# A change to a kernel

A Trainium2 kernel in Tile. Each change is traced through the code before it is run; then its result is given, and at the end why.

## The inputs

From the reference program:

~~~python
D_MODEL = 2048
BATCH = 1
SEQ = 512
DEPTH = 1
CHUNK = 64
Q_BLOCK = 128
D_SSM = D_MODEL // 2
SSD_HEADDIM = 64
SSD_HEADS = D_SSM // SSD_HEADDIM
SSD_GROUPS = 2
SSD_STATE = 128
SSD_CONV = 4
SSD_CONV_DIM = D_SSM + 2 * SSD_GROUPS * SSD_STATE
MLA_V = 128
MLA_HEADS = (D_MODEL - D_SSM) // MLA_V
MLA_NOPE = 128
MLA_ROPE = 64
MLA_Q_RANK = 512
MLA_KV_RANK = 256
ROPE_THETA = 10000.0
D_IN_PROJ = D_SSM + SSD_CONV_DIM + SSD_HEADS + MLA_Q_RANK + MLA_KV_RANK + MLA_ROPE
D_FF = 5632
FFN_CONV = 3
PLE_DIM = 256
NORM_EPS = 1e-6
kernel_name = "hybrid_ssd_mla_convffn_ple_block"
~~~

The reference program's inputs, by name, type and shape:

~~~text
x: float32 [1, 512, 2048]
p: float32 [1, 1, 512, 256]
positions: int32 [1, 512]
mix_norm_w: float32 [1, 2048]
w_in: float32 [1, 2048, 3408]
conv_w: float32 [1, 4, 1536]
conv_b: float32 [1, 1536]
dt_bias: float32 [1, 16]
a_log: float32 [1, 16]
d_skip: float32 [1, 16]
ssd_norm_w: float32 [1, 1024]
q_a_norm_w: float32 [1, 512]
w_q_b: float32 [1, 512, 1536]
kv_a_norm_w: float32 [1, 256]
w_kv_b: float32 [1, 256, 2048]
w_out: float32 [1, 2048, 2048]
ffn_norm_w: float32 [1, 2048]
w_ffn_up: float32 [1, 2048, 11264]
ffn_conv_w: float32 [1, 3, 11264]
ffn_conv_b: float32 [1, 11264]
w_ffn_down: float32 [1, 5632, 2048]
ple_norm_w: float32 [1, 2048]
w_ple_gate: float32 [1, 2048, 2048]
b_ple_gate: float32 [1, 2048]
w_ple_proj: float32 [1, 256, 2048]
ple_post_norm_w: float32 [1, 2048]
final_norm_w: float32 [2048]
~~~

## The kernel

This version passes the check below. Parts that the changes do not touch are left out, as marked.

~~~python
import math
from contextlib import ExitStack
import concourse.bass as bass
import concourse.tile as tile
from concourse import mybir
from concourse._compat import with_exitstack
F32 = mybir.dt.float32
F32R = mybir.dt.float32r
F16 = mybir.dt.float16
BF16 = mybir.dt.bfloat16
F8 = mybir.dt.float8e4
I32 = mybir.dt.int32
AF = mybir.ActivationFunctionType
ALU = mybir.AluOpType
AX = mybir.AxisListType
P = 128
S = 512
NT = S // P
DM = 2048
KT = DM // P
D_SSM = 1024
NH = 16
HD = 64
CH = 64
NST = 128
QR = 512
KVR = 256
MH = 8
NOPE = 128
ROPE = 64
VD = 128
DFF = 5632
PLE = 256
EPS = 1e-6
SCALE = 1.0 / math.sqrt(NOPE + ROPE)
BIG = 3.0e38
EXPO = 0x7F800000
XMAX = 45.26
PI = 3.1415925
RND = 12582912.0
# ... lines 41 to 46 left out
_LAYOUT = [
# ... lines 48 to 53 left out
_OFF = {}
# ... lines 55 to 58 left out
NCONST = _o
NEARLY = 128 + 16 + 4
@with_exitstack
def block_kernel(ctx, tc, ins, out, dbg=None, stop=None):
    nc = tc.nc
    PS = bass.MemoryType.PSUM
# ... lines 65 to 68 left out
    cpool = ctx.enter_context(tc.tile_pool(name="cpool", bufs=1))
    small = ctx.enter_context(tc.tile_pool(name="small", bufs=1))
    wpool = ctx.enter_context(tc.tile_pool(name="wpool", bufs=1))
    spool = ctx.enter_context(tc.tile_pool(name="spool", bufs=57))
    dpool = ctx.enter_context(tc.tile_pool(name="dpool", bufs=1, space=bass.MemoryType.DRAM))
    ph1, php = ctx.enter_context(ExitStack()), ctx.enter_context(ExitStack())
    banks = [php.enter_context(tc.tile_pool(name="psum", bufs=8, space=PS))]
    cnt = [0]
    def nm(s):
        cnt[0] += 1
        return f"{s}_{cnt[0]}"
    def slot(name, dt=F32, shape=(512,)):
        return spool.tile([P, *shape], dt, tag="s", name=nm(name))
    def bank(name):
        return banks[0].tile([P, 512], F32, tag="ps", name=nm(name))
    def tiny(name, w=4, bufs=6):
        return small.tile([P, w], F32, tag=f"t{w}_{bufs}", name=nm(name), bufs=bufs)
    def D(name, ap):
        if dbg is not None:
            dbg(nc, name, ap)
    cst = cpool.tile([P, NCONST], F32, name="cst")
    nc.scalar.dma_start(cst[:, :NEARLY], consts[:, :NEARLY])
    def C(name, a=0, b=None):
        o, w = _OFF[name]
        return cst[:, o + a:o + (w if b is None else b)]
    ident = C("ident")
    onesr = cpool.tile([P, P], F32R, name="onesr")
    nc.vector.memset(onesr.bitcast(F32), 1.0)
    ones = onesr.bitcast(F32)
    def shaped(t, shape):
        if len(shape) == 2:
            return t[:, :shape[0] * shape[1]].rearrange("p (a b) -> p a b", a=shape[0])
        return t[:, :shape[0]]
    def wload(src, shape):
        raw = wpool.tile([P, 1024], F32, tag="raw", name=nm("raw"), bufs=6)
        v = shaped(raw, shape)
        nc.sync.dma_start(v, src)
        return v
    def wparts(shape):
        hi = wpool.tile([P, 1024], F32R, tag="hi", name=nm("whi"), bufs=3)
        lo = wpool.tile([P, 1024], F32R, tag="lo", name=nm("wlo"), bufs=3)
        return shaped(hi, shape), shaped(lo, shape)
    def wsplit(src, shape):
        raw = wload(src, shape)
        hi, lo = wparts(shape)
        nc.scalar.copy(hi, raw)
        nc.vector.tensor_tensor(lo, raw, hi.bitcast(F32), ALU.subtract)
        return hi, lo
    def wunit(w, k0, nk, c0, ncol):
        return wsplit(w[k0 * P:(k0 + nk) * P, c0:c0 + ncol].rearrange("(k p) c -> p k c", p=P),
                      (nk, ncol))
    class Stream:
        def __init__(self, specs):
            self.specs, self.i = specs, 0
            self.nxt = wunit(*specs[0])
        def get(self):
            cur = self.nxt
            self.i += 1
            self.nxt = wunit(*self.specs[self.i]) if self.i < len(self.specs) else None
            return cur
    def acc3(ps, a, b, first, last):
        nc.tensor.matmul(ps, a[0], b[0], start=first, stop=False)
        nc.tensor.matmul(ps, a[0], b[1], start=False, stop=False)
        nc.tensor.matmul(ps, a[1], b[0], start=False, stop=last)
    def cols(w, k, m):
        return w[0][:, k, m * P:(m + 1) * P], w[1][:, k, m * P:(m + 1) * P]
    def split(src, name, new=None):
        hi = (new or slot)(name + "h", F32R)
        lo = (new or slot)(name + "l", F32R)
        nc.scalar.copy(hi, src)
        nc.vector.tensor_tensor(lo, src, hi.bitcast(F32), ALU.subtract)
        return hi, lo
    def split_gain(src, g, name):
        hi = slot(name + "h", F32R)
        lo = slot(name + "l", F32R)
        nc.scalar.activation(hi, src, AF.Copy, scale=g)
        nc.vector.scalar_tensor_tensor(lo, src, g, hi.bitcast(F32), ALU.mult, ALU.subtract)
        return hi, lo
    class SumSq:
        def __init__(self, name):
            self.name, self.n, self.acc, self.last = name, 0, None, None
        def add(self, src, apart=False):
            sq = slot(self.name + "sq")
            nc.scalar.activation(sq, src, AF.Square)
            if self.n == 0:
                self.acc = sq
            elif apart:
                self.last = sq
            else:
                nc.gpsimd.tensor_tensor(self.acc, self.acc, sq, ALU.add)
            self.n += 1
        def tok(self, dim):
            ps = bank(self.name + "ss")
            for t in range(NT):
                vs = [self.acc] if self.last is None else [self.acc, self.last]
                for i, v in enumerate(vs):
                    nc.tensor.matmul(ps[:, t:t + 1], v[:, t * P:(t + 1) * P], ones[:, 0:1],
                                     start=i == 0, stop=i == len(vs) - 1)
            ms = tiny("ms")
            nc.vector.tensor_scalar(ms, ps[:, :NT], 1.0 / dim, EPS, ALU.mult, ALU.add)
            self.rt = tiny("rt")
            nc.gpsimd.tensor_tensor(self.rt, ms, C("mhalf"), ALU.pow)
            return self.rt
        def diag(self):
            hi = small.tile([P, NT], F32R, tag="rth", name=nm("rth"), bufs=2)
            lo = tiny("rtl")
            nc.vector.tensor_copy(hi, self.rt)
            nc.vector.tensor_tensor(lo, self.rt, hi.bitcast(F32), ALU.subtract)
            self.dg = []
            for v in (hi.bitcast(F32), lo):
                d = slot("dg", F32R)
                nc.vector.tensor_tensor(d.rearrange("p (t q) -> p t q", t=NT),
                                        ident.unsqueeze(1).to_broadcast([P, NT, P]),
                                        v.unsqueeze(2).to_broadcast([P, NT, P]), ALU.mult)
                self.dg.append(d)
        def bcast(self):
            pb = bank(self.name + "bc")
            for i in range(2):
                nc.tensor.matmul(pb, onesr, self.dg[i], start=i == 0, stop=i == 1)
            rb = slot(self.name + "rb")
            nc.scalar.copy(rb, pb)
            return rb
    onesb = cpool.tile([P, P], BF16, name="onesb")
    nc.vector.memset(onesb, 1.0)
    junk = cpool.tile([P, 1024], F8, name="junk")
    ncol = [0]
    def scale_sum(st16, *more):
        if len(banks) == 1:
            b, o = bank("tot"), 0
        else:
            b, o = banks[1], ncol[0]
            ncol[0] += 1 + len(more)
        for i, v in enumerate((st16, *more)):
            nc.tensor.matmul(b[:, o + i:o + i + 1], onesb, v, start=True, stop=True)
        return [b[:, o + i:o + i + 1] for i in range(1 + len(more))]
    def scale_of(tot, f):
        t = small.tile([P, 1], F32, tag="sct", name=nm("sct"), bufs=4)
        p = small.tile([P, 1], F32, tag="scp", name=nm("scp"), bufs=12)
        q = small.tile([P, 1], F32, tag="scq", name=nm("scq"), bufs=8)
        nc.vector.tensor_scalar(t, tot, f, 1e-30, ALU.mult, ALU.max)
        nc.vector.tensor_scalar(p.bitcast(I32), t.bitcast(I32), EXPO, None, ALU.bitwise_and)
        nc.vector.tensor_scalar(q.bitcast(I32), t.bitcast(I32), EXPO, EXPO, ALU.bitwise_and, ALU.bitwise_xor)
        return p, q
    def stat16(st):
        s16 = small.tile([P, 1], BF16, tag="st16", name=nm("st16"), bufs=4)
        with nc.allow_low_precision("a bound, used for a power of two"):
            nc.vector.reduce_sum(s16, st, AX.X)
        return s16
    def pair16(src, q, new=None):
        w = src.shape[1]
        t = slot("h16", F16, (2, 512))
        nc.scalar.activation(t[:, 0], src, AF.Copy, scale=q)
        nc.vector.scalar_tensor_tensor(t[:, 1], src, q, t[:, 0], ALU.mult, ALU.subtract)
        return t[:, 0], t[:, 1]
    def drive(main, filler):
        debt = 0.0
        for wait in main:
            debt += wait
            while debt > 0.0 and filler is not None:
                d = next(filler, None)
                if d is None:
                    filler = None
                else:
                    debt -= d
    xd = dpool.tile([KT, P, S], F32, name="xd")
    ext = ph1.enter_context(tc.tile_pool(name="ext1", bufs=1))
    def eslot(name, dt=F32):
        return ext.tile([P, 512], dt, tag="e", name=nm(name), bufs=8)
# ... lines 237 to 247 left out
    def prep_x(kt):
        if kt == 0:
            xr[0] = shaped(wpool.tile([P, 1024], F32, tag="raw", name=nm("raw"), bufs=6), (NT, 256))
            for i in range(2):
                nc.sync.dma_start(xr[0][:, :, i * P:(i + 1) * P],
                                  x[:, i * P:(i + 1) * P].rearrange("(t p) f -> p t f", p=P))
        elif kt % 2 == 0:
            xr[0] = wload(x[:, kt * P:(kt + 2) * P].rearrange("(t p) f -> p t f", p=P), (NT, 256))
        pt = bank("xt")
# ... lines 257 to 263 left out
    def prep_w(kt):
        raw = wload(w_in[kt * P:(kt + 1) * P, 2560:3408], (848,))
        hi, lo = wparts((848,))
        for a, b, o in (((0, 256, 16), (256, 832, 16)) if kt == 0 else ((0, 832, 16),)) + ((832, 848, -832),):
            nc.scalar.copy(hi[:, a:b], raw[:, a + o:b + o])
            nc.vector.tensor_tensor(lo[:, a:b], raw[:, a + o:b + o], hi[:, a:b].bitcast(F32), ALU.subtract)
        wA.append((hi, lo))
# ... lines 271 to 331 left out
    xs = ext.tile([P, 8, S], F32, tag="big", name="xs", bufs=1)
# ... lines 333 to 399 left out
    def rotate(dst, src, rows, co, si):
        tmp = slot("rt")
        for b0 in range(0, rows, 64):
            nc.vector.tensor_tensor(tmp[b0:b0 + 32], src[b0 + 32:b0 + 64], si[b0 + 32:b0 + 64], ALU.mult)
            nc.vector.tensor_tensor(tmp[b0 + 32:b0 + 64], src[b0:b0 + 32], si[b0:b0 + 32], ALU.mult)
        nc.vector.tensor_tensor(dst[:rows], src[:rows], co[:rows], ALU.mult)
        nc.vector.tensor_tensor(dst[:rows], dst[:rows], tmp[:rows], ALU.add)
    A = {}
# ... lines 408 to 430 left out
    def mla_split():
        A["kg"] = [split_gain(kva[j], C("kvag", j, j + 1), "kg") for j in range(2)]
        yield 0.0
        A["qg"] = [split_gain(qa[j], C("qag", j, j + 1), "qg") for j in range(4)]
        yield 3.0
# ... lines 436 to 441 left out
    dtt = small.tile([P, 4, 64], F32, name="dtt")
    cda = small.tile([P, 8, 16], F32, name="cda")
    dtt = small.tile([P, NT, 64], F32, name="dtt")
    cda = small.tile([P, NT, 16], F32, name="cda")
    adh = small.tile([P, NT, 16], F32R, name="adh")
    adl = small.tile([P, NT, 16], F32, name="adl")
    strictr = cpool.tile([P, P], F32R, name="strictr")
# ... lines 449 to 462 left out
    def h3(t, h=8):
        return t.rearrange("p (h d) -> p h d", h=h)
    def ssd_group(g):
        G = {}
# ... lines 467 to 469 left out
        def seg_a(q):
# ... lines 471 to 492 left out
            bt = v["bt"] = small.tile([P, P], F32, tag="bt", name=nm("bt"), bufs=2)
            nc.scalar.copy(bt, pb[:, :P])
            cbm = v["cbm"] = small.tile([P, P], F32, tag="cbm", name=nm("cbm"), bufs=2)
# ... lines 496 to 618 left out
    def mla_pair(hp):
# ... lines 620 to 702 left out
        def transposes(i):
            for kb in range(NT):
# ... lines 705 to 713 left out
                else:
                    pf = small.tile([P, P], F32, tag="pf", name=nm("pf"), bufs=2)
                    nc.scalar.copy(pf, pt[:, cs])
                    pt_parts[i, kb] = pf
        def values(i):
# ... lines 719 to 729 left out
            if j == 0:
                ym[0] = ext.tile([P, 8, S], F32R, tag="big", name="ymh", bufs=1)
# ... lines 732 to 754 left out
                             u == 1 and k == 3)
                if u == 1:
                    for m in range(2):
                        j = cu * 2 + m
                        if xT[j] is None:
                            xT[j] = slot("xT")
                            nc.sync.dma_start(xT[j], xd[j])
                        nc.vector.tensor_tensor(xT[j], ps[m], xT[j], ALU.add)
                        done(j)
                yield 5.2
    def w_out_specs(half):
        return [(w_out, half * 8 + u * 4, 4, cu * 256, 256) for cu in range(8) for u in range(2)]
    pnd = dpool.tile([NT, 4, P, 512], F32, name="pnd")
    prs = small.tile([P, NT], F32, name="prs")
    class Proj:
        def __init__(self):
            praw = wload(p.rearrange("(t p) f -> p t f", p=P), (NT, 256))
            self.pp = []
            for k in range(2):
                pt = bank("ppt")
                for t in range(NT):
                    nc.tensor.transpose(pt[:, t * P:(t + 1) * P], praw[:, t, k * P:(k + 1) * P], ident)
                self.pp.append(split(pt, "pT"))
            self.raw, self.w = [], []
        def load(self, nb):
            self.raw.append(wload(w_proj[:, nb * 512:(nb + 1) * 512].rearrange("(k p) c -> p k c", p=P), (2, 512)))
        def split(self, nb):
            hi, lo = wparts((2, 512))
            nc.scalar.copy(hi, self.raw[nb])
            nc.vector.tensor_tensor(lo, self.raw[nb], hi.bitcast(F32), ALU.subtract)
            self.w.append((hi, lo))
        def mm(self, nb, *ts):
            w = self.w[nb]
            for t in ts:
                a = slice(t * P, (t + 1) * P)
                ps = bank("pp")
                for k in range(2):
                    acc3(ps, (self.pp[k][0][:, a], self.pp[k][1][:, a]), (w[0][:, k], w[1][:, k]),
                         k == 0, k == 1)
                pr = slot("prj")
                nc.scalar.copy(pr, ps)
                nc.gpsimd.dma_start(pnd[t, nb], pr)
    pss = small.tile([P, NT, 4], F32, name="pss")
    pload = {}
    def proj_load(t, nb, new):
        pload[t, nb] = new("prj")
        nc.sync.dma_start(pload[t, nb], pnd[t, nb])
    def proj_square(t, nb):
        nc.scalar.activation(junk[:, :512], pload[t, nb], AF.Square, accum_out=pss[:, t, nb:nb + 1], saturate=False)
    def proj_norm():
        ms = tiny("ms")
        nc.vector.reduce_sum(ms, pss, AX.X)
        nc.vector.tensor_scalar(ms, ms, 1.0 / DM, EPS, ALU.mult, ALU.add)
        nc.gpsimd.tensor_tensor(prs, ms, C("mhalf"), ALU.pow)
    def chain(*gens):
        for g in gens:
            yield from g
    def mla():
        for hp in range(4):
            yield from mla_pair(hp)
    main = mla()
    gn = gate_norm(1)
    next(gn)
    next(main)
    next(gn)
    next(main)
    next(gn)
    fill = w_out_gen(0, Stream(w_out_specs(0)), lambda j: None)
    drive(main, fill)
    for _ in fill:
        pass
    n1 = SumSq("n1")
    xg = [None] * KT
    def gain_hi(j):
        xg[j] = slot("xgh", F32R), slot("xgl", F32R)
        nc.scalar.activation(xg[j][0], xT[j], AF.Copy, scale=C("pleg", j, j + 1))
        n2.add(xT[j])
    def gain_lo(j):
        nc.vector.scalar_tensor_tensor(xg[j][1], xT[j], C("pleg", j, j + 1), xg[j][0].bitcast(F32),
                                       ALU.mult, ALU.subtract)
    NCK = DFF // 512
    class Scaled:
        def __init__(self, specs):
            self.specs, self.loaded, self.seen, self.summed, self.parted, self.done = specs, 0, 0, 0, 0, 0
            self.raw, self.sum, self.parts, self.p, self.q = {}, {}, {}, {}, {}
            self.st, self.st16, self.st16old, self.tot = {}, {}, {}, {}
            self.size = {}
            for sp in specs:
                self.size[sp[5]] = self.size.get(sp[5], 0) + 1
        def load(self, upto):
            while self.loaded < min(upto, len(self.specs)):
                i = self.loaded
                w, k0, nk, c0, ncol, g, blocks = self.specs[i]
                if i and i % 7 == 0:
                    r = ext2.tile([P, 1024], F32, tag="raw", name=nm("raw"), bufs=1)
                else:
                    r = wpool.tile([P, 1024], F32, tag="raw", name=nm("raw"), bufs=6)
                self.raw[i] = r
                nc.sync.dma_start(shaped(r, (nk, ncol)),
                                  w[k0 * P:(k0 + nk) * P, c0:c0 + ncol].rearrange("(k p) c -> p k c", p=P))
                self.loaded += 1
        def look(self, upto):
            while self.seen < min(upto, self.loaded):
                i = self.seen
                g = self.specs[i][5]
                if g not in self.st:
                    self.st[g] = [small.tile([P, 4], F32, tag="wst", name=nm("wst"), bufs=4), 0]
                st = self.st[g]
                nc.scalar.activation(junk, self.raw[i], AF.Abs, accum_out=st[0][:, st[1]:st[1] + 1],
                                     saturate=False)
                st[1] += 1
                self.seen += 1
        def stat(self):
            for g in [g for g, st in self.st.items() if st[1] == self.size[g]]:
                st, n = self.st.pop(g)
                self.st16[g] = stat16(st[:, :n])
        def early(self):
            self.st16old.update(self.st16)
            self.st16 = {}
        def total(self):
            if self.st16old:
                self.tot.update(zip(self.st16old, scale_sum(*self.st16old.values())))
                self.st16old = {}
        def scale(self):
            for g in list(self.tot):
                self.p[g], self.q[g] = scale_of(self.tot.pop(g), 2.0 ** -13)
        def sums(self, upto):
            while self.summed < min(upto, self.loaded):
                i = self.summed
                if self.specs[i][6]:
                    r = self.raw[i].rearrange("p (a b c) -> p a b c", a=2, b=4)
                    t = self.sum[i] = ext2.tile([P, 4, 2, P], F32, tag="sum", name=nm("sum"), bufs=3)
                    e = nc.gpsimd.tensor_tensor
                    e(t[:, 0], r[:, :, 0], r[:, :, 2], ALU.add)
                    e(t[:, 1], t[:, 0], r[:, :, 1], ALU.subtract)
                    e(t[:, 2], r[:, :, 1], r[:, :, 0], ALU.subtract)
                    e(t[:, 3], r[:, :, 3], t[:, 1], ALU.subtract)
                self.summed += 1
        def two(self, src, q, tag):
            n = 1
            for d in src.shape[1:]:
                n *= d
            t = wpool.tile([P, 2, n], F16, tag=tag, name=nm("w16"), bufs=3)
            v = [t[:, i] if len(src.shape) == 2 else t[:, i].rearrange("p (a b) -> p a b", a=src.shape[1])
                 for i in range(2)]
            nc.scalar.activation(v[0], src, AF.Copy, scale=q)
            nc.vector.scalar_tensor_tensor(v[1], src, q, v[0], ALU.mult, ALU.subtract)
            return t
        def split(self, upto):
            while self.parted < min(upto, len(self.specs)) and self.specs[self.parted][5] in self.q:
                i = self.parted
                r, q = self.raw.pop(i), self.q[self.specs[i][5]]
                if self.specs[i][6]:
                    a = self.two(r.rearrange("p (a b) -> p a b", a=2)[:, :, P:], q, "hi")
                    b = self.two(self.sum.pop(i).rearrange("p s a b -> p (s a b)"), q, "lo")
                    self.parts[i] = (a.rearrange("p s (a b c) -> p s a b c", a=2, b=3),
                                     b.rearrange("p s (i a c) -> p s a i c", i=4, a=2))
                else:
                    self.parts[i] = self.two(r, q, "hi")
                self.parted += 1
        def step(self):
            i = self.done
            self.early()
            self.stat()
            for f in first.pop(i, []):
                f()
            self.split(i + 3)
            self.load(i + 10)
            if i:
                self.look(i + 9)
            self.sums(i + 5)
            for f in agenda.pop(i, []):
                f()
            self.done += 1
            return self.parts.pop(i), self.specs[i][5]
        def mid(self):
            self.total()
            self.scale()
    first, agenda = {}, {}
    def plan(d, k, f):
        d.setdefault(fw.done + k - 1, []).append(f)
    PLAIN = 4
    def up_specs(c, gi):
        h, part = gi // 2, gi % 2
        return [(w_up, u * 4, 4, part * DFF + c * 512 + h * 256, 256, ("u", c, gi), c > 0 or gi >= PLAIN)
                for u in range(4)]
    def down_specs(c, cu):
        return [(w_down, c * 4, 4, cu * 256, 256, ("d", c, cu // 2), False)]
    work = []
    for c in range(NCK):
        for gi in range(4):
            work.append(("u", c, gi))
            d = (c - 2, 3) if gi == 0 else (c - 1, gi - 1)
            if d[0] >= 0:
                work.append(("d", *d))
    work += [("d", NCK - 2, 3)] + [("d", NCK - 1, i) for i in range(4)]
    fspecs = []
    for kind, c, i in work:
        if kind == "u":
            fspecs += up_specs(c, i)
        else:
            fspecs += down_specs(c, 2 * i) + down_specs(c, 2 * i + 1)
    fw = Scaled(fspecs)
    gst = tiny("gst", 1, 1)
    nc.vector.tensor_reduce(gst, C("ffng"), AX.X, ALU.max, apply_absolute_value=True)
    gp, gq = scale_of(scale_sum(stat16(gst))[0], 4 * XMAX * 2.0 ** -13)
    gs = small.tile([P, KT], F32, name="gs")
    nc.vector.tensor_scalar(gs, C("ffng"), gq, None, ALU.mult)
    cup = small.tile([P, 1], F32, name="cup")
    nc.vector.tensor_scalar(cup, gp, 0.25, None, ALU.mult)
    proj = None
    n = 0
    for _ in w_out_gen(1, Stream(w_out_specs(1)), lambda j: n1.add(xT[j], j == KT - 1)):
        n += 1
        if n == 2:
            proj = Proj()
        elif n == 6:
            fw.load(3)
        elif n in (8, 9, 10):
            fw.look(n - 7)
        elif n == 11:
            proj.load(0)
            proj.split(0)
        elif n == 13:
            fw.load(4)
            fw.look(4)
            fw.stat()
        elif n == 15:
            fw.st16old, fw.st16 = fw.st16, {}
            fw.mid()
            proj.load(1)
    D("x1", xT[5])
    xz, x0, x1, x3, x2 = {}, {}, {}, {}, {}
    lo_, hi_ = slice(0, 256), slice(256, 512)
    def two_parts(t, a, src, b):
        nc.scalar.copy(t[:, 0, a], src[:, b])
        nc.vector.tensor_tensor(t[:, 1, a], src[:, b], t[:, 0, a], ALU.subtract)
    def prep_norm(j):
        xz[j] = slot("z")
        nc.vector.scalar_tensor_tensor(xz[j], xT[j], gs[:, j:j + 1], rb1, ALU.mult, ALU.mult)
    def prep_a(j):
        if j + 2 < KT:
            prep_norm(j + 2)
        t = (x0, x1)[j % 2][j // 2] = slot("x16", F16, (2, 512))
        two_parts(t, slice(0, 512), xz[j], slice(0, 512))
    def prep_sums(kp):
        z0, z1 = xz[2 * kp], xz[2 * kp + 1]
        e = nc.gpsimd.tensor_tensor
        e(z0[:, lo_], z0[:, hi_], z0[:, lo_], ALU.subtract)
        e(z0[:, hi_], z1[:, hi_], z0[:, hi_], ALU.subtract)
        e(z1[:, hi_], z1[:, hi_], z0[:, lo_], ALU.subtract)
        e(z1[:, lo_], z1[:, hi_], z1[:, lo_], ALU.subtract)
    def prep_b(kp):
        x3[kp] = slot("x16", F16, (2, 512))
        two_parts(x3[kp], slice(0, 512), xz.pop(2 * kp), slice(0, 512))
        if kp % 2 == 0:
            x2[kp] = slot("x16", F16, (2, 512))
        two_parts(x2[kp // 2 * 2], (lo_, hi_)[kp % 2], xz[2 * kp + 1], hi_)
    def prep_c(kp):
        two_parts(x0[kp], hi_, xz.pop(2 * kp + 1), lo_)
    def blocks(kp):
        def v(t, c):
            return t[:, 0, c], t[:, 1, c]
        return (v(x0[kp], lo_), v(x1[kp], lo_), v(x1[kp], hi_), v(x3[kp], lo_),
                v(x2[kp // 2 * 2], (lo_, hi_)[kp % 2]), v(x3[kp], hi_), v(x0[kp], hi_))
    feed = ctx.enter_context(ExitStack())
    feed.enter_context(tc.manual_schedule())
    ph1.close()
    ph2 = ctx.enter_context(ExitStack())
    ext2 = ph2.enter_context(tc.tile_pool(name="ext2", bufs=1))
    proj.load(2)
    proj.mm(0, 0, 1)
    proj.split(1)
    proj.load(3)
    n1.tok(DM)
    n1.diag()
    proj.mm(0, 2, 3)
    proj.split(2)
    rb1 = n1.bcast()
    fw.load(5)
    prep_norm(0)
    prep_norm(1)
    for t in range(NT):
        prep_a(t)
        proj.mm(1, t)
    proj.split(3)
    fw.load(6)
    for t in range(NT):
        prep_a(4 + t)
        proj.mm(2, t)
    fw.split(1)
    fw.load(8)
    for t in range(NT):
        proj.mm(3, t)
    php.close()
    banks[0] = ctx.enter_context(tc.tile_pool(name="psum2", bufs=7, space=PS))
    psumt = ctx.enter_context(tc.tile_pool(name="psumt", bufs=1, space=PS))
    banks.append(psumt.tile([P, 512], F32, name="tots"))
    def fslot(name, dt=F32):
        return ext2.tile([P, 512], dt, tag="f", name=nm(name), bufs=3)
    def blocks_mm(q, parts, u):
        a, b = parts
        for p in range(2):
            b11, b21, b22, t1, t2, t3, t4 = blocks(u * 2 + p)
            a11, a22, a12 = [(a[:, 0, p, i], a[:, 1, p, i]) for i in range(3)]
            B = [(b[:, 0, p, i], b[:, 1, p, i]) for i in range(4)]
            for bank_, half, wt, xx in (
                    (0, 0, a12, b21), (0, 1, B[1], t2), (1, 0, a11, b11), (1, 1, a22, t4),
                    (2, 0, B[0], t1), (2, 1, B[3], b22), (3, 0, B[2], t3)):
                ps = q[bank_][:, half * 256:half * 256 + 256]
                st0, sp0 = u == 0 and p == 0, u == 3 and p == 1
                for i, (wi, xi) in enumerate(((0, 0), (0, 1), (1, 0))):
                    nc.tensor.matmul(ps, wt[wi], xx[xi], start=st0 and i == 0 and half == 0,
                                     stop=sp0 and i == 2, skip_group_check=True)
            if p == 0:
                fw.mid()
    def plain_mm(q, parts, u):
        w = parts.rearrange("p s (k c) -> p s k c", c=256)
        for k in range(4):
            x = (x0, x1)[k % 2][u * 2 + k // 2]
            for m in range(2):
                acc3(q[m], cols((w[:, 0], w[:, 1]), k, m), (x[:, 0], x[:, 1]), u + k == 0, u + k == 6)
            if k == 1:
                fw.mid()
    def blocks_out(q, e):
        p1, u2 = e[:, 0], e[:, 4]
        tt = nc.vector.tensor_tensor
        def halves(t):
            return t.rearrange("p (a b) -> p a b", a=2)
        tt(e[:, 2::2], halves(q[0]), p1.unsqueeze(1).to_broadcast([P, 2, 256]), ALU.add)
        tt(e[:, 3], q[2][:, :256], u2, ALU.add)
        tt(e[:, 1], q[3][:, :256], u2, ALU.add)
        tt(e[:, 0], e[:, 1], q[1][:, 256:], ALU.subtract)
        tt(e[:, 1:4:2], halves(q[2]), e[:, 1:4:2], ALU.add)
    squares = [(t, nb) for t in range(NT) for nb in range(4)]
    class Up:
        def __init__(self, c):
            self.c, self.gv, self.gate, self.parts = c, [None] * 4, [None] * 2, []
            self.st = small.tile([P, 4], F32, tag="gst", name=nm("gst"), bufs=2)
        def group(self, gi):
            h, part = gi // 2, gi % 2
            plain = self.c == 0 and gi < PLAIN
            q = [bank("pu") for _ in range(2 if plain else 4)]
            for u in range(4):
                n = gi * 4 + u
                if self.c == 0:
                    if n == 2:
                        for kp in (7, 0, 1, 2, 3, 4, 5, 6):
                            plan(agenda, 1, lambda kp=kp: prep_sums(kp))
                    if n == 0:
                        for j in range(8, 12):
                            plan(agenda, 1, lambda j=j: (prep_a(j), fw.look(j - 3)))
                    if n == 1:
                        plan(first, 1, fw.early)
                        for j in range(12, 16):
                            plan(agenda, 1, lambda j=j: prep_a(j))
                    if 8 <= n < 12:
                        plan(agenda, 1, lambda kp=n * 2 - 16: (prep_b(kp), prep_b(kp + 1)))
                if 15 <= self.c * 16 + n < 19:
                    plan(agenda, 1, lambda kp=(self.c * 16 + n - 15) * 2: (prep_c(kp), prep_c(kp + 1)))
                parts, g = fw.step()
                (plain_mm if plain else blocks_mm)(q, parts, u)
            t = part * 44 + self.c * 4 + h * 2
            taps, o = [], []
            e = None if plain else ext2.tile([P, 5, 256], F32, tag="e", name=nm("e"), bufs=2)
            us = q if plain else [e.rearrange("p a b -> p (a b)")[:, m * 512:m * 512 + 512] for m in range(2)]
            final = self.c == NCK - 1 and gi == 3
            def out():
                taps.append(small.tile([P, 6], F32, tag="taps", name=nm("taps"), bufs=3))
                nc.vector.tensor_scalar(taps[0], C("fcw", t * 3, t * 3 + 6), fw.p[g], cup, ALU.mult, ALU.mult)
                if not plain:
                    blocks_out(q, e)
            def tap(d, m):
                nc.vector.scalar_tensor_tensor(o[m][:, d:], us[m][:, :S - d], taps[0][:, m * 3 + 2 - d:m * 3 + 3 - d],
                                               o[m][:, d:], ALU.mult, ALU.add)
            def conv0():
                for m in range(2):
                    o.append((fslot if part else slot)("o"))
                    nc.scalar.activation(o[m], us[m], AF.Identity, scale=taps[0][:, m * 3 + 2:m * 3 + 3],
                                         bias=C("fcb", t + m, t + m + 1))
            def conv1():
                for m in range(2):
                    tap(1, m)
                    if plain or final:
                        tap(2, m)
            def conv2():
                for m in range(2):
                    if not plain and not final:
                        nc.scalar.activation(us[m], us[m], AF.Copy, scale=taps[0][:, m * 3:m * 3 + 1])
            def conv3():
                for m in range(2):
                    if not plain and not final:
                        nc.gpsimd.tensor_tensor(o[m][:, 2:], o[m][:, 2:], us[m][:, :S - 2], ALU.add)
                    if part:
                        (nc.vector if final else nc.gpsimd).tensor_tensor(self.gate[m], self.gate[m], o[m], ALU.mult)
            def done():
                for m in range(2):
                    if part == 0:
                        nc.scalar.activation(o[m], o[m], AF.Silu)
                    else:
                        i = h * 2 + m
                        self.gv[i] = self.gate[m]
                        nc.scalar.activation(junk[:, :512], self.gv[i], AF.Abs, accum_out=self.st[:, i:i + 1],
                                             saturate=False)
                if part == 0:
                    self.gate = o
            if not plain:
                plan(first, 1, lambda: nc.scalar.copy(e[:, 0], q[1][:, :256]))
            w = ((1, 1, 2, 2, 2, 2) if final else (1, 1, 2, 3, 3, 4) if plain else
                 (1, 2, 3, 4, 5, 6) if self.c == 0 else (1, 2, 3, 4, 5, 6))
            for k, f in zip(w, (out, conv0, conv1, conv2, conv3, done)):
                plan(first if f is out and (self.c, gi) == (1, 0) else agenda, k, f)
            if squares and self.c > 1:
                t_nb = squares.pop(0)
                plan(agenda, 2, lambda: proj_load(*t_nb, fslot))
                plan(agenda, 4, lambda: proj_square(*t_nb))
                if not squares:
                    plan(agenda, 4, proj_norm)
            if gi == 3:
                a, b, c = (3, 4, 4) if final else (7, 8, 8) if self.c == 0 else (7, 9, 10)
                plan(first, a, self.stat)
                plan(agenda, b, lambda: self.pair(0))
                plan(agenda, c, lambda: self.pair(2))
        def stat(self):
            fw.st16old[self] = stat16(self.st)
        def pair(self, a):
            self.parts += [pair16(v, fw.q[self]) for v in self.gv[a:a + 2]]
    n2 = SumSq("n2")
    def ffn_down(up, cu, inv):
        w, g = fw.step()
        w = w.rearrange("p s (k c) -> p s k c", c=256)
        if cu % 2 == 0:
            inv = small.tile([P, 1], F32, tag="inv", name=nm("inv"), bufs=3)
            nc.vector.tensor_scalar(inv, fw.p[g], fw.p[up], 0.25, ALU.mult, ALU.mult)
        pss = [bank("pn"), bank("pn")]
        for m in range(2):
            for k in range(4):
                acc3(pss[m], cols((w[:, 0], w[:, 1]), k, m), up.parts[k], k == 0, k == 3)
            if m == 0:
                fw.mid()
        for m in range(2):
            j = cu * 2 + m
            nc.vector.scalar_tensor_tensor(xT[j], pss[m], inv, xT[j], ALU.mult, ALU.add)
            if up.c == NCK - 1:
                plan(agenda, 1, lambda j=j: gain_hi(j))
                plan(agenda, 2, lambda j=j: gain_lo(j))
        return inv
    ups = {}
    for kind, c, i in work:
        if kind == "u":
            if i == 0:
                ups[c] = Up(c)
            ups[c].group(i)
        else:
            if c == NCK - 1 and i == 3:
                st = Stream([(w_gate, u * 2, 2, nb * 512, 512) for nb in range(4) for u in range(8)])
            inv = ffn_down(ups[c], 2 * i, None)
            ffn_down(ups[c], 2 * i + 1, inv)
    for k in sorted(agenda):
        for f in agenda.pop(k):
            f()
    D("x2", xT[5])
    feed.close()
    ph2.close()
    ext3 = ctx.enter_context(tc.tile_pool(name="ext3", bufs=1))
    bcs = []
    for name in ("ple_post_norm_w", "b_ple_gate", "final_norm_w"):
        b = ext3.tile([P, DM], F32, name=name)
        nc.sync.dma_start(b, ins[name][0:1, :].to_broadcast([P, DM]))
        bcs.append(b)
    pwb, bgb, fwb = bcs
    fss = small.tile([P, NT, 4], F32, name="fss")
    fms = small.tile([P, NT], F32, name="fms")
    xk, pn = {}, {}
    def x_back(nb, t):
        px = bank("pxt")
        for j in range(4):
            nc.tensor.transpose(px[:, j * P:(j + 1) * P], xT[nb * 4 + j][:, t * P:(t + 1) * P], ident)
        xk[t, nb] = slot("xk")
        nc.scalar.copy(xk[t, nb], px)
    def embed(nb, t):
        cs = slice(nb * 512, (nb + 1) * 512)
        pn[t, nb] = slot("pn")
        nc.sync.dma_start(pn[t, nb], pnd[t, nb])
        nc.vector.scalar_tensor_tensor(pn[t, nb], pn[t, nb], prs[:, t:t + 1], pwb[:, cs], ALU.mult, ALU.mult)
    rt2 = [None]
    gts = {}
    def gate_a(t, nb, ps):
        gt = gts[t, nb] = ext3.tile([P, 512], F32, tag="gt", name=nm("gt"), bufs=4)
        nc.vector.scalar_tensor_tensor(gt, ps, rt2[0][:, t:t + 1], bgb[:, nb * 512:(nb + 1) * 512],
                                       ALU.mult, ALU.add)
        nc.scalar.activation(gt, gt, AF.Sigmoid)
    def gate_b(t, nb):
        cs = slice(nb * 512, (nb + 1) * 512)
        gt, o = gts[t, nb], pn[t, nb]
        nc.vector.tensor_tensor(o, gt, o, ALU.mult)
        nc.vector.tensor_tensor(o, xk[t, nb], o, ALU.add)
        nc.scalar.activation(gt, o, AF.Square, accum_out=fss[:, t, nb:nb + 1])
        if nb < 3:
            nc.gpsimd.tensor_tensor(o, o, fwb[:, cs], ALU.mult)
        if nb == 2:
            nc.vector.reduce_sum(fms[:, t:t + 1], fss[:, t, :3], AX.X)
            nc.vector.tensor_scalar(fms[:, t:t + 1], fms[:, t:t + 1], 1.0 / DM, EPS, ALU.mult, ALU.add)
    frs = {}
    def final_a(t):
        ms = tiny("fm", 1, 4)
        nc.vector.tensor_scalar(ms, fss[:, t, 3:4], 1.0 / DM, fms[:, t:t + 1], ALU.mult, ALU.add)
        frs[t] = tiny("fr", 1, 4)
        nc.gpsimd.tensor_tensor(frs[t], ms, C("mhalf", 0, 1), ALU.pow)
    def final_b(t, nb):
        cs = slice(nb * 512, (nb + 1) * 512)
        o, fr = pn[t, nb], frs[t]
        if nb == 3:
            nc.vector.scalar_tensor_tensor(o, o, fr, fwb[:, cs], ALU.mult, ALU.mult)
        elif nb == 2 and t == NT - 1:
            nc.vector.tensor_scalar(o, o, fr, None, ALU.mult)
        else:
            nc.scalar.activation(o, o, AF.Copy, scale=fr)
        (nc.scalar if nb == 1 and t == NT - 1 else nc.sync).dma_start(out[t * P:(t + 1) * P, cs], o)
    def gate_mm(ps, t, w, kt):
        ts = slice(t * P, (t + 1) * P)
        acc3(ps, (xg[kt][0][:, ts], xg[kt][1][:, ts]), (w[0][:, kt % 2], w[1][:, kt % 2]),
             kt == 0, kt == KT - 1)
    for nb in range(4):
        ps = [bank("pg") for _ in range(NT)]
        late = 3 if nb == 3 else 0
        for u in range(8 - late):
            w = st.get()
            for k in range(2):
                for t in range(NT):
                    gate_mm(ps[t], t, w, u * 2 + k)
            if nb == 0 and u >= 1 and u <= 4:
                for t in range(NT):
                    x_back(u - 1, t)
            if nb == 0 and u == 5:
                rt2[0] = n2.tok(DM)
            if u == 4:
                for t in range(NT):
                    embed(nb, t)
        if late:
            ws = [st.get() for _ in range(late)]
            with tc.manual_schedule():
                for t in range(NT):
                    for i, w in enumerate(ws):
                        for k in range(2):
                            gate_mm(ps[t], t, w, (8 - late + i) * 2 + k)
                    gate_a(t, nb, ps[t])
                    if t > 0:
                        for i in (3, 0, 1):
                            final_b(t - 1, i)
                    gate_b(t, nb)
                    if t > 0:
                        final_b(t - 1, 2)
                    final_a(t)
                for i in (2, 0, 1, 3):
                    final_b(NT - 1, i)
        else:
            for t in range(NT):
                gate_a(t, nb, ps[t])
            for t in range(NT):
                gate_b(t, nb)
_INV_FREQ = [
    1.0, 0.7498942017555237, 0.5623413324356079, 0.4216965138912201,
    0.3162277638912201, 0.23713737726211548, 0.17782793939113617, 0.1333521455526352,
    0.10000000149011612, 0.0749894231557846, 0.05623413249850273, 0.04216964915394783,
    0.03162277489900589, 0.023713737726211548, 0.017782794311642647, 0.013335213996469975,
    0.009999999776482582, 0.007498942315578461, 0.005623413249850273, 0.0042169648222625256,
    0.003162277629598975, 0.0023713738191872835, 0.0017782794311642647, 0.0013335214462131262,
    0.0010000000474974513, 0.0007498941849917173, 0.000562341301701963, 0.0004216965171508491,
    0.0003162277571391314, 0.00023713737027719617, 0.00017782794020604342, 0.0001333521504420787,
]
_W = ["w_in", "w_q_b", "w_kv_b", "w_out", "w_ffn_up", "w_ffn_down", "w_ple_gate", "w_ple_proj"]
def _arrays(inputs):
    import numpy as np
    a = {k: np.ascontiguousarray(v) for k, v in inputs.items()}
    f = np.float32
    def cols(v):
        return v.reshape(-1, P).T
    def pad(v):
        o = np.zeros((P, v.shape[1]), f)
        o[:v.shape[0]] = v
        return o
    i, j = np.arange(P)[:, None], np.arange(P)[None, :]
    fr = np.array(_INV_FREQ, f)
    parts = {
        "ident": np.eye(P, dtype=f),
        "ones": np.ones((P, P), f),
        "mhalf": np.full((P, 4), -0.5, f),
        "strict": (i > j).astype(f),
        "tri": (i <= j).astype(f),
        "minmask": np.where((i < CH) & (j >= CH), -BIG, BIG).astype(f),
        "freq": np.tile(fr, 4)[:, None],
        "sgn": np.where((np.arange(P) % 64) < 32, 1.0, -1.0).astype(f)[:, None],
        "mixg": cols(a["mix_norm_w"]), "ffng": cols(a["ffn_norm_w"]), "pleg": cols(a["ple_norm_w"]),
        "qag": cols(a["q_a_norm_w"]), "kvag": cols(a["kv_a_norm_w"]), "ssdg": cols(a["ssd_norm_w"]),
        "convw": a["conv_w"].reshape(4, 12, P).transpose(2, 1, 0).reshape(P, 48),
        "convb": cols(a["conv_b"]),
        "dskip": np.repeat(a["d_skip"].reshape(8, 2), HD, axis=1).T,
        "dtb": pad(a["dt_bias"].reshape(16, 1)), "alog": pad(a["a_log"].reshape(16, 1)),
        "fcw": a["ffn_conv_w"].reshape(3, 88, P).transpose(2, 1, 0).reshape(P, 264),
        "fcb": cols(a["ffn_conv_b"]),
    }
    d = {"consts": np.ascontiguousarray(np.concatenate([parts[n] for n, _ in _LAYOUT], axis=1))}
    d["x"] = a["x"].reshape(S, DM)
    d["p"] = a["p"].reshape(S, PLE)
    d["positions"] = a["positions"].reshape(1, S)
    for k in _W:
        d[k] = a[k].reshape(a[k].shape[1:])
    d["b_ple_gate"] = a["b_ple_gate"].reshape(1, DM)
    d["ple_post_norm_w"] = a["ple_post_norm_w"].reshape(1, DM)
    d["final_norm_w"] = a["final_norm_w"].reshape(1, DM)
    return d
def kernel(**inputs):
    import numpy as _np
    import concourse.bacc as _bacc
    import concourse.tile as _tile
    from concourse import mybir as _mybir
    from concourse.bass_utils import run_bass_kernel_spmd as _run
    nc = _bacc.Bacc("TRN2", target_bir_lowering=False, num_devices=1)
    arrays, aps = {}, {}
    for name, a in _arrays(inputs).items():
        arrays[f"in_{name}_dram"] = a
        aps[name] = nc.dram_tensor(f"in_{name}_dram", a.shape, _mybir.dt.from_np(a.dtype),
                                   kind="ExternalInput").ap()
    out = nc.dram_tensor("out_0_dram", (S, DM), F32, kind="ExternalOutput").ap()
    with _tile.TileContext(nc) as tc:
        block_kernel(tc, aps, out)
    r = _run(nc, [arrays], core_ids=[0])
    return r.results[0]["out_0_dram"].reshape(1, S, DM)
~~~

## The check

Each version is built for the chip and then run in the instruction-level simulator with its race detector on. The run must end, and the outputs must be finite and agree with the reference within bounds. A version can fail by a data race, a semaphore race, a deadlock, NaN or inf, wrong values, a read of memory that it has not written, or a refusal by the build. The simulator fills memory that was never written with NaN and refuses most reads of bytes that still belong to an earlier tile. Tile gives a tile its slot at its first write; tiles of one tag take their slots in the order in which the code first writes them, while other ready work may be reordered; a deadlock over slots is found when the kernel is built.

## Change 1, to the kernel above

~~~diff
--- before.py
+++ after.py
@@ -952,6 +952,10 @@
     for kind, c, i in work:
         if kind == "u":
             fspecs += up_specs(c, i)
+            if (c, i) == (NCK - 1, 3):
+                fspecs += down_specs(NCK - 2, 3)
+        elif (c, i) == (NCK - 2, 1):
+            fspecs += down_specs(c, 2)
         else:
             fspecs += down_specs(c, 2 * i) + down_specs(c, 2 * i + 1)
     fw = Scaled(fspecs)
@@ -1110,8 +1114,8 @@
                             plan(agenda, 1, lambda j=j: prep_a(j))
                     if 8 <= n < 12:
                         plan(agenda, 1, lambda kp=n * 2 - 16: (prep_b(kp), prep_b(kp + 1)))
-                if 15 <= self.c * 16 + n < 19:
-                    plan(agenda, 1, lambda kp=(self.c * 16 + n - 15) * 2: (prep_c(kp), prep_c(kp + 1)))
+                if 13 <= self.c * 16 + n < 17:
+                    plan(agenda, 1, lambda kp=(self.c * 16 + n - 13) * 2: (prep_c(kp), prep_c(kp + 1)))
                 parts, g = fw.step()
                 (plain_mm if plain else blocks_mm)(q, parts, u)
             t = part * 44 + self.c * 4 + h * 2
@@ -1171,7 +1175,7 @@
                 if not squares:
                     plan(agenda, 4, proj_norm)
             if gi == 3:
-                a, b, c = (3, 4, 4) if final else (7, 8, 8) if self.c == 0 else (7, 9, 10)
+                a, b, c = (4, 5, 5) if final else (7, 8, 8) if self.c == 0 else (8, 10, 11)
                 plan(first, a, self.stat)
                 plan(agenda, b, lambda: self.pair(0))
                 plan(agenda, c, lambda: self.pair(2))
@@ -1205,6 +1209,10 @@
             if i == 0:
                 ups[c] = Up(c)
             ups[c].group(i)
+            if (c, i) == (NCK - 1, 3):
+                ffn_down(ups[NCK - 2], 3, inv1)
+        elif (c, i) == (NCK - 2, 1):
+            inv1 = ffn_down(ups[c], 2, None)
         else:
             if c == NCK - 1 and i == 3:
                 st = Stream([(w_gate, u * 2, 2, nb * 512, 512) for nb in range(4) for u in range(8)])
~~~

### Trace

1. The hunks in order.
 - `fspecs`: ("u",10,3) gets `down_specs(9, 3)` after its four specs, and ("d",9,1) keeps only `down_specs(9, 2)`. This touches the `raw` tags (6 in `wpool`, 1 in `ext2`), `wst`, `hi` and `lo`.
 - `prep_c`: the window on `self.c * 16 + n` moves from 15..18 to 13..16. This touches the upper half of `x0` and `xz`.
 - The offsets of `stat` and `pair` become (4,5,5) for the final group and (8,10,11) for c of 1 to 9. This touches `fw.st16old`, `fw.q` and the `h16` slots.
 - The work loop: `ffn_down(ups[9], 3, inv1)` now follows group (10,3), and ("d",9,1) runs only cu=2 and stores `inv1`.

2. Spec indices with NCK = 11. Before c=10 there are 160 up specs. The down specs are 64 for c=0..7 plus 6 for (8,0..2), so 230 in all. The rest follow:
 - u(10,0): 230–233; d(8,3): 234–235; u(10,1): 236–239
 - d(9,0): 240–241; u(10,2): 242–245
 - d(9,1) with cu=2: 246; u(10,3): 247–250; cu=3: 251
 - d(9,2): 252–253; d(9,3): 254–255; d(10,0): 256–257

 The execution loop takes steps in the same order: one at 246, four at 247–250, and one at 251. Does any step pop the wrong weights? It does not, since both lists moved alike.

3. Scale group. `down_specs` keys by `cu // 2`, so 246 and 251 both carry ("d",9,1), and `self.size` for it is 2. The order of one step i is `early`, `stat`, `split(i + 3)`, `load(i + 10)`, `look(i + 9)`, then `mid` during the matmuls. `stat` takes a group only when `st[1] == self.size[g]`.
 - An ordinary four-spec group Y..Y+3: Y+3 is looked at in step Y-5, its stat comes in Y-4, and early and mid in Y-3. `q` exists for the split in step Y-2, exactly where `split(i + 3)` first reaches Y.
 - The new group: 251 is looked at in step 243 (`look(252)`). Its stat comes in step 244 and early in step 245. `total` and `scale` run in the mid of step 245, so `q` first exists at the split of step 246.

 Would `self.parts.pop(246)` raise KeyError at build? `split(249)` in step 246 parts 246, 247 and 248 before the pop, so it does not. The split is nevertheless two steps later than before.

4. What the late split does to the raw slots.
 - Step 243: `split(246)` parts up to 245. `load(253)` brings in 252, which is 7·36 and goes to `ext2`. The previous `ext2` tile there, 245, has just been split. `look(252)` reads 251.
 - Step 244: `split(247)` finds no `q` for 246 and parts nothing. `load(254)` issues raw 253, and 253 % 7 = 1, so it goes to `wpool`. `look(253)` reads 252.
 - Step 245: `split(248)` again parts nothing. `load(255)` issues 254, and `look(254)` reads raw 253.
 - Step 246: `split(249)` at last reads raw 246.

 Is a `wpool` slot free for 253? The live ones are 246, 247, 248, 249, 250 and 251. That is six tiles against `bufs=6`, with 252 in `ext2`. None is released before its split, and the earliest split is that of 246 in step 246. In ordinary operation the seven live raws are i+3..i+9, six plus one, so the passing budget has no spare slot.

5. Could the slot wait resolve itself? The DMA into raw 253 waits for the accessors of raw 246. Its last readers are `nc.scalar.activation(v[0], src, AF.Copy, scale=q)` on ScalarE and the `scalar_tensor_tensor` on VectorE, both from step 246. Step 245 puts `nc.scalar.activation(junk, self.raw[i], AF.Abs, ...)` for i=253 on ScalarE ahead of that copy. It reads raw 253, so it waits for the DMA. The Trainium skill's TensorE page states that ScalarE's queue is strict FIFO, so the copy for 246 cannot pass the blocked Abs.

 The cycle is: DMA 253 → release of raw 246 → ScalarE copy of 246 → ScalarE Abs of 253 → DMA 253.

6. Could the scheduler place the copy before the Abs? This stretch runs after `feed.enter_context(tc.manual_schedule())` and before `feed.close()`, so the written order is taken as the issue order. The Abs of 253 is written in step 245, and the `q` of 246 comes only from the mid of 245. In written order the Abs is first. The remaining uncertainty is whether the manual schedule permits a reorder. Its name and the careful step plan indicate that it does not.

7. Do other users of `raw` free a slot? The `Proj` raws were split long before. The gate `Stream` starts at ("d",10,3), much later. No slot comes from there.

8. The `prep_c` move. The lambda runs inside `fw.step()`, before that step's matmuls. At n=13 it writes x0[0] and x0[1], last read by `plain_mm` at n=12 with u=0. At n=14 it writes 2 and 3, read at n=13. At n=15 it writes 4 and 5, read at n=14. At 16 it writes 6 and 7, read at n=15. The first block reads start at 16 with kp 0 and 1. The source `xz[2*kp+1]` is finished by `prep_sums` at n=2, and its upper half is read by `prep_b` at n=8..11. The order holds, so the values are intact.

9. The offsets. After group (10,3) `fw.done` is 251, so k=4 is step 254 and k=5 is step 255. `stat` fills `st16old` before the mid of 254, both pairs run in 255, and the first read of `up.parts` is in 256. The last `done` runs at k=2, step 252. For c of 1 to 8, stat is at k=8 and its mid in the same step, the pairs are at k=10 and 11, and the first down read is at k=13. For c=9, `ffn_down` takes over one spec later, but d(9,0) at 240 still comes after the pairs. `ffn_down(10,0)` also finds its `q`.

10. `inv1`: tag `inv` has 3 buffers and no `inv` is allocated between 246 and 251. Cu=3 skips the `cu % 2 == 0` branch and uses the tile passed in. Its `fw.p[g]` factor is the same group's, so the scale is right.

11. Weighing. `prep_c`, the pair timing and `inv1` all close. The split specs 246 and 251 share one power-of-two scale. That holds raw 246 two steps too long against a pool with exactly enough slots, and it closes a cycle through ScalarE in steps 244 to 246. It depends on no data or timing, only on the written order being kept. The forecast is a deadlock over the `raw` slots, found when the kernel is built.

Verdict before the run: it deadlocks (chance of passing: 9 in 100).

### Result

The version deadlocked.

~~~text
DeadlockException: Deadlock detected!
Tile raw_3123_19882 (needed by I-19883, InstDMACopy from kernel.py::853) is waiting for a slot of tag 'raw' of pool 'wpool' (bufs=6); all of that tag's slots are held by raw_3076_19484, raw_3081_19542, raw_3087_19604, raw_3096_19672, raw_3104_19723, raw_3116_19773.
Tile sum_3143_20026 (needed by I-20027, InstTensorTensor from kernel.py::888) is waiting for a slot of tag 'sum' of pool 'ext2' (bufs=3); all of that tag's slots are held by sum_3121_19831, sum_3125_19886, sum_3130_19947.
If the tiles on a line above must be live at the same time, raise bufs= for their tag or give some of them another tag.
  line 1388, in kernel: with _tile.TileContext(nc) as tc:
~~~

## Trying a fix

Steps 3 to 5 found it: raw_3123_19882 is raw 253, and raw_3076 to raw_3116 are raws 246 to 251, held because 246 and 251 share a scale group. The 'sum' line follows from it. Each spec needs its own group and its own `inv`.

~~~diff
--- before.py
+++ after.py
@@ -940,5 +940,5 @@
                 for u in range(4)]
     def down_specs(c, cu):
-        return [(w_down, c * 4, 4, cu * 256, 256, ("d", c, cu // 2), False)]
+        return [(w_down, c * 4, 4, cu * 256, 256, ("d", c, cu // 2, (c, cu) == (NCK - 2, 3)), False)]
     work = []
     for c in range(NCK):
@@ -1188,5 +1188,5 @@
         w, g = fw.step()
         w = w.rearrange("p s (k c) -> p s k c", c=256)
-        if cu % 2 == 0:
+        if inv is None:
             inv = small.tile([P, 1], F32, tag="inv", name=nm("inv"), bufs=3)
             nc.vector.tensor_scalar(inv, fw.p[g], fw.p[up], 0.25, ALU.mult, ALU.mult)
@@ -1211,7 +1211,7 @@
             ups[c].group(i)
             if (c, i) == (NCK - 1, 3):
-                ffn_down(ups[NCK - 2], 3, inv1)
+                ffn_down(ups[NCK - 2], 3, None)
         elif (c, i) == (NCK - 2, 1):
-            inv1 = ffn_down(ups[c], 2, None)
+            ffn_down(ups[c], 2, None)
         else:
             if c == NCK - 1 and i == 3:
~~~

Spec 246 is now looked at in step 238 and scaled in 240, before its split in 244. Spec 251 is scaled in 245 and split in 249, so raws leave on the ordinary schedule. The new costs include one column of 512 in `tots`, one short-lived `scp` and `scq` tile and one `inv` of three. The moved pair offsets peak near 54 of 57 `spool` slots by count. A fault hidden by the deadlock is the remaining risk, and it seems small. Chance of passing: 88 in 100.

The patched version passed the check.

The pass confirms that with 246 and 251 in separate scale groups the build orders every slot; the patched version was not run on a chip. The patch cures the fault for the check and keeps all parts of the change. It gives up the shared scale and `inv`, at one more of each. "Each spec needs its own group" is the choice made here, not a rule: what the fault asks is that raw 246 be split before the access that needs its slot. No hunk was tested alone.

## Why change 1 failed

The deciding rule comes from the code and the message: under the written order the build deadlocks when an instruction waits for a slot that only a later instruction on the same engine frees, and here the `Abs` of raw 253 on ScalarE waits, through its DMA, for the slot of raw 246, whose split has its ScalarE copy written after that `Abs`. Before the change the two specs of a down group stood side by side, so `st[1] == self.size[g]` held, and `q` existed, before `split(i + 3)` first reached the group.

On a chip. The build stops while the instructions are being ordered, so no program exists and nothing reaches a chip.

The trace in hindsight. Steps 3 to 5 decided it, and their indices recount correctly. Step 9 is false in "`ffn_down` takes over one spec later": down group (9,0) stays at 240, and of the down specs only cu=3 moves, from 247 to 251, four later. The result settles the doubt in step 6: the written order was kept and the copy was not moved ahead of the `Abs`. The trace did not foresee the `sum` wait that the message also lists. Steps 8 and 10 named no fault. The patched version keeps the `prep_c` shift of step 8 and all the offsets of step 9, and passes; it replaces the shared `inv1` of step 10 with a separate `inv`. No step rested on left-out lines.

To carry over. When a change separates weight units that share one scale, find the step in which the last unit is looked at, derive when the first can be split, and count the raw slots held until then under the manual order.
